# A change to a kernel

A Trainium2 kernel in raw Bass. Each change is traced through the code before it is run; then its result is given, and at the end why.

## The inputs

From the reference program:

~~~python
D_MODEL = 1024
BATCH = 1
SEQ = 512
DEPTH = 2
GRID_W = 64
CTX_LEN = 256
N_MIXERS = 2
N_FNET_LAYERS = (DEPTH + 1) // 2
N_RWKV_LAYERS = DEPTH // 2
N_VRES_LAYERS = N_RWKV_LAYERS - 1
FNET_GROUPS = 4
FNET_GROUP_DIM = D_MODEL // FNET_GROUPS
HEAD_SIZE = 64
N_HEADS = D_MODEL // HEAD_SIZE
D_DECAY_LORA = 64
D_AAA_LORA = 64
D_MV_LORA = 32
D_GATE_LORA = 128
N_DIRS = 2
N_EXPERTS = 16
D_EXPERT = 1024
CAPACITY_FACTOR = 2
NORM_EPS = 1e-6
LNX_EPS = 64e-5
HEAD_DIM = 64
N_GROUP_HEADS = 4
GROUP_WIDTH = N_GROUP_HEADS * HEAD_DIM
MIX_WIDTH = 4 * GROUP_WIDTH
MLA_Q_RANK = 256
MLA_KV_RANK = 128
MLA_NOPE = 64
MLA_ROPE = 32
MLA_V = 64
SWA_KV_HEADS = 2
SWA_WINDOW = 128
IDX_HEADS = 8
IDX_DIM = 32
DSA_TOPK = 256
FOX_HEADS = 4
D_FF = 4 * D_MODEL
ROPE_THETA = 10000.0
Q_BLOCK = 128
EPS = 1e-6
IN_WIDTH = sum(IN_SPLITS)
_drawn_inputs = setup_inputs
def setup_inputs(seed=0):
    out = dict(first_inputs(seed))
    for name, value in second_inputs(seed + 1).items():
        if name != "x":
            out[name + "_2"] = value
    return out
def setup_inputs(seed=0):
    import zlib
    import numpy as np
    out = dict(_drawn_inputs(seed))
    spreads = {}
    factors = {'ada_b': 3.033,
     'fnet_bo': 7.535,
     'rw_w1': 3.38,
     'rw_w2': 3.361,
     'rw_lnx_b': 8.0,
     'mla_q_norm_2': 8.0,
     'mla_kv_norm_2': 5.794,
     'swa_sinks_2': 8.0,
     'fox_b_f_2': 3.88}
    for name, (base, spread) in spreads.items():
        noise = np.random.default_rng([zlib.crc32(name.encode()), seed]).standard_normal(out[name].shape)
        drawn = base * np.exp(spread * noise) if base else spread * noise
        out[name] = __import__('jax').numpy.asarray(drawn.astype(out[name].dtype))
    for name, factor in factors.items():
        out[name] = (out[name] * factor).astype(out[name].dtype)
    return out
~~~

## The kernel

This version passes the check below. Parts that the changes do not touch are left out, as marked.

~~~python
import concourse.bass as bass
from concourse import mybir
from contextlib import ExitStack, contextmanager
import math
import numpy as np
D = 1024
KT = D // 128
NX, NC = 512, 256
NE = 16
CAPX, CAPC = 2 * NX // NE, 2 * NC // NE
FILL = CAPX + CAPC
HALF = 512
RING = 3
ADA_SLABS, FNET_SLABS, EXPERT_SLABS, RWKV_SLABS, LAYER_SLABS = 24, 4, 6, 10, 24
SLABS = ADA_SLABS + FNET_SLABS + 2 * NE * EXPERT_SLABS + RWKV_SLABS + 2 * LAYER_SLABS
WORK = 24 * 1024 + 256
LORA_SLAB = ADA_SLABS + FNET_SLABS + NE * EXPERT_SLABS + 7
CH, GC = 64, 4
NCH, NCX = (NX + NC) // CH, NX // CH
HEADS = 4
TOPK = 128
NEG = -1e30
F_TILES = 18
TM_W = 652
VEC = {}
# ... lines 26 to 30 left out
NVEC = _n
# ... lines 32 to 46 left out
PER = {
# ... lines 48 to 54 left out
    def __init__(self):
        self.n = 0
        self.loops = []
    def at(self, more=0):
        v = self.n + more
        for i, per in self.loops:
            v = i * per + v
        return v
def place_in(order, name):
    return order.index(name) + 1
class Side:
    def __init__(self, eng, K):
        self.eng, self.K = eng, K
        self.t = {k: Tally() for k in ("slab", "filled", "fed", "asked", "answered", "afilled", "masked", "weighted", "normalised")}
        self.bank, self.abank, self.width = 0, 0, 8
    def add(self, name):
        self.t[name].n += 1
        return 1
    def next(self, name):
        self.t[name].n += 1
        return self.t[name].at()
    def first_bank(self):
        self.bank = 0
        return self.t["filled"].at()
    def reuses(self):
        return self.bank >= self.width
    def reused(self):
        return self.t["filled"].at(1 - self.width)
    def next_bank(self):
        self.bank += 1
        return self.K.banks[(self.bank - 1) % self.width]
    def split_banks(self):
        self.bank, self.abank, self.width = 0, 0, 4
    def next_act_bank(self):
        self.abank += 1
        return self.K.banks[4 + (self.abank - 1) % 4]
    def act_reuses(self):
        return self.abank >= 4
    def act_reused(self):
        return self.t["afilled"].at(-3)
    def mask_value(self, i, no):
        return i * PER["pair"]["masked"] + no
    def group(self, order, name):
        i, per = self.pair
        return i * per[order] + (self.K.first[order] + place_in(self.K.orders[order], name))
    def slot(self):
        return self.t["slab"].n % RING
    def landed(self):
        turn = self.t["slab"]
        v = 16 * (turn.n // RING + 1)
        for i, per in turn.loops:
            v = i * (16 * per // RING) + v
        return v
    def next_slab(self):
        self.t["slab"].n += 1
        return self.K.ring[(self.t["slab"].n - 1) % RING]
    @contextmanager
    def loop(self, name, turns):
        first = {k: t.n for k, t in self.t.items()}
        with self.eng.Fori(0, turns) as i:
            for k, t in self.t.items():
                t.loops.append((i, PER[name].get(k, 0)))
            yield i
            for k, t in self.t.items():
                t.loops.pop()
                got = t.n - first[k]
                if got and got != PER[name].get(k, 0):
                    self.K.wrong.add((name, k, got))
                if got:
                    t.n = first[k] + PER[name].get(k, 0) * turns
def build(nc, slabs_d, vecs_d, tabs1_d, tabs2_d, aux_d, x_d, ctx_d, out_d, spill_d):
    f32 = mybir.dt.float32
    ALU = mybir.AluOpType
    ACT = mybir.ActivationFunctionType
    AX = mybir.AxisListType.X
    stack = ExitStack()
    with stack:
        def sb(name, shape):
            return stack.enter_context(nc.sbuf_tensor(name, shape, f32))
        def sem(name):
            return stack.enter_context(nc.semaphore(name))
# ... lines 136 to 142 left out
        work = sb("work", [128, WORK])
        ksum_t = sb("ksum_t", [128, NX])
        P = [stack.enter_context(nc.psum_tensor(f"bank{i}", [128, 512], f32)) for i in range(8)]
        slab_loaded = [sem(f"slab_loaded{s}") for s in range(RING)]
        filled_act, drained_act, masked, spilled, pe_steps, weighted, normalised = (sem(n) for n in ("filled_act", "drained_act", "masked", "spilled", "pe_steps", "weighted", "normalised"))
        slab_used, filled, drained, fed, mix_used = (sem(n) for n in ("slab_used", "filled", "drained", "fed", "mix_used"))
        asked, answered, tables_loaded, aux_loaded, stored = (sem(n) for n in ("asked", "answered", "tables_loaded", "aux_loaded", "stored"))
# ... lines 150 to 153 left out
        def vec(name):
            return vecs[:, VEC[name][0]:VEC[name][1]]
        def tab(name):
            return tabs1[:, TAB1[name][0]:TAB1[name][1]]
        def cut(whole, at, *shape):
            n = math.prod(shape)
            v = whole[:, at:at + n]
            if len(shape) == 2:
                v = v.rearrange("p (a b) -> p a b", a=shape[0])
            if len(shape) == 3:
                v = v.rearrange("p (a b c) -> p a b c", a=shape[0], b=shape[1])
            return v
        def flat(t):
            return t[:, :, :].rearrange("p a b -> p (a b)")
        ident, ones, headones = tab("ident"), tab("ones"), tab("headones")
        levels = tab("level").rearrange("p (d l c) -> p d l c", d=2, l=6)
        strict = tab("strict").rearrange("p (d c) -> p d c", d=2)
        incl = tab("incl").rearrange("p (d c) -> p d c", d=2)
        norm_g = vec("norm_g").rearrange("p (l j k) -> p l j k", l=2, j=2)
        mixes = vec("mix").rearrange("p (j k) -> p j k", j=6)
# ... lines 174 to 181 left out
        AB = cut(work, 0, 6, 4 * 512)
        htok = cut(work, 0, 6, D)
        o = 6 * D
        aff_wide, o = cut(work, o, 6, NE + 2), o + 6 * (NE + 2)
        stok, o = cut(work, o, 6, NE + 2), o + 6 * (NE + 2)
        aff = aff_wide[:, :, 0:NE]
        amax, o = cut(work, o, 6), o + 6
        affe, o = cut(work, o, 2, 6), o + 12
        affT, o = cut(work, o, 768), o + 768
        left, o = cut(work, o, 768), o + 768
        slot, o = cut(work, o, 768), o + 768
        top8, o = cut(work, o, 8), o + 8
        pickx, o = [cut(work, o + j * 4 * CAPX, 4, CAPX) for j in range(2)], o + 8 * CAPX
        pickc, o = [cut(work, o + j * 2 * CAPC, 2, CAPC) for j in range(2)], o + 4 * CAPC
        eselx, o = cut(work, o, 2 * CAPX), o + 2 * CAPX
        eselc, o = cut(work, o, 2 * CAPC), o + 2 * CAPC
        xsT, o = [cut(work, o + j * KT * 96, KT, 96) for j in range(2)], o + 2 * KT * 96
        hid, o = [cut(work, o + j * KT * 96, KT, 96) for j in range(2)], o + 2 * KT * 96
        gact, o = cut(work, o, 4, 96), o + 4 * 96
        putx, o = cut(work, o, NX), o + NX
        putc, o = cut(work, o, NC), o + NC
        gate, o = cut(work, o, 2), o + 2
        ysx, o = cut(work, o, D), o + D
        ysc, o = cut(work, o, D), o + D
        ones768, o = cut(work, o, 768), o + 768
        Rx, o = cut(work, 0, KT, NX), KT * NX
# ... lines 208 to 217 left out
        NT, MT, QB, QK, BK, AM = ([] for _ in range(6))
# ... lines 219 to 239 left out
        XX = [z.rearrange("p (x c n) -> p x c n", x=2, c=NCH) for z in (rxf[:, 0:1536], scaled[0])]
        X, XT = ([z[:, j, :, :] for z in XX] for j in range(2))
        T = MT
        NL = [rxf[:, 1536 + j * 768:1536 + (j + 1) * 768].rearrange("p (c n) -> p c n", c=NCH) for j in range(2)]
        WU = [z.rearrange("p (c n) -> p c n", c=NCH) for z in (rxf[:, 1536:3072], scaled[1])]
# ... lines 245 to 248 left out
        Z = [Zs[:, d * CH:(d + 1) * CH] for d in range(2)]
# ... lines 250 to 259 left out
        def tab2(name):
            return tabs2[:, TAB2[name][0]:TAB2[name][1]]
# ... lines 262 to 272 left out
        ring_in = flat(ring[(SLABS - 2 * LAYER_SLABS + 5) % RING])
        SS, PTs = ([z, cut(ring_in, j * HEADS * NX, HEADS, NX)] for j, z in enumerate((S, PT)))
        score, rest, keep = Fm[:, 0, :], Fm[:, 1, :], Fm[:, 2, :]
        cumk = rcf.rearrange("p (h n) -> p h n", h=HEADS)
# ... lines 277 to 280 left out
        mx, mxn, sums, esink = ([hcf[:, at + 4 * j:at + 4 * j + 4] for at in (1344, 1920)] for j in range(4))
# ... lines 282 to 284 left out
        OT = hx
        def heads(v):
            out = []
            for h in range(HEADS):
                r, r32 = 64 * (h % 2), 32 * h
                rows, rows32 = slice(r, r + 64), slice(r32, r32 + 32)
                if v == "mla":
                    out.append(([(QN, h // 2, KN, h // 2, rows), (QR, None, Fm, 16, rows32)],
                                (VA, 128 * (h // 2)), h // 2, rows))
                elif v == "swa":
                    out.append(([(Fm, 3 + h // 2, Fm, 5, rows)], (VT, 0), 2 + h // 2, rows))
                elif v == "dsa":
                    out.append(([(Fm, 6 + h // 2, Fm, 8 + h // 2, rows)], (VT, 128 + 128 * (h // 2)), 4 + h // 2, rows))
                else:
                    out.append(([(Fm, 12 + h // 2, Fm, 14 + h // 2, rows)], (VT, 384 + 128 * (h // 2)), 6 + h // 2, rows))
            return out
        SCALE = {"mla": 96 ** -0.5, "swa": 64 ** -0.5, "dsa": 64 ** -0.5, "fox": 64 ** -0.5}
        VARIANTS = ("mla", "swa", "dsa", "fox")
        ROPED = [(Fm, 3, 64), (Fm, 4, 64), (Fm, 5, 64), (Fm, 6, 64), (Fm, 7, 64), (Fm, 8, 64), (Fm, 9, 64),
                 (QR, None, 32), (Fm, 10, 32), (Fm, 11, 32), (Fm, 16, 32), (Fm, 17, 32)]
        def tile(t, j):
            return t if j is None else t[:, j, :]
        def span(v, i):
            return (128 * max(0, i - 1) if v == "swa" else 0), 128 * (i + 1)
        ATTENTION = [(v, i) for v in VARIANTS for i in range(4)]
        CHAIN = [tuple(range(NCH)), (3, 2, 1, 0) + tuple(range(NCH - 1, 3, -1))]
        BATCHES = [slice(GC * b, GC * b + GC) for b in range(3)]
        def gathers(ctx):
            return (range(0, 4), range(4, KT)) if ctx else (range(0, KT),)
        UNITS = [(d_, bi_, b_) for d_ in range(2) for bi_, b_ in enumerate(BATCHES)]
        PAIR_DVE = [("sum", 0), ("sum", 1)] + [("vt", b_) for b_ in range(3)]
        PAIR_DVE += [(n_, d_, b_) for d_, b_, _ in UNITS for n_ in ("NT", "MT")]
        PAIR_DVE += [("X0", d_, b_) for d_, b_, _ in UNITS]
        PAIR_DVE += [("XX", d_, l_, b_) for l_ in range(1, 6) for d_, b_, _ in UNITS]
        PAIR_DVE += [(n_, d_, b_) for d_, b_, _ in UNITS for n_ in ("AR", "Bc", "Y0") if b_ or n_ != "Y0"]
        PAIR_ACT = [("pre", d_, j_) for d_ in range(2) for j_ in range(4)]
        PAIR_ACT += [(n_, d_, b_) for d_, b_, _ in UNITS for n_ in ("BK", "At")]
        PAIR_ACT += [("MV", d_, b_) for d_, b_, _ in UNITS]
        PAIR_ACT += [("T", d_, l_, b_) for l_ in range(1, 6) for d_, b_, _ in UNITS]
        PAIR_ACT += [("WU", d_, b_) for d_, b_, _ in UNITS]
        def mask_no(d, l, b):
            return 6 * l + 3 * d + b + 1
        W_MIX = [(1, "w", 1, 1), (4, "a", 1, 1), (5, "g", 1, 1), (0, "r", 4, 2), (2, "k", 4, 2), (3, "v", 4, 2)]
# ... lines 328 to 345 left out
        def _(pe):
            me = Side(pe, K)
            t = me.t
            def mm(out, lhsT, rhs, k, n):
                return pe.matmul(out, lhsT, rhs, start=(k == 0), stop=(k == n - 1))
            def square_sums(parts):
                pe.wait_ge(fed, me.next("fed"))
                pe.wait_ge(drained, me.first_bank())
                for sq, n, w in parts:
                    if me.reuses():
                        pe.wait_ge(drained, me.reused())
                    b = me.next_bank()
                    for k in range(n):
                        m = mm(b[:, 0:w], ones, sq[:, k, 0:w], k, n)
                    m.then_inc(filled, me.add("filled"))
            def transposed(parts):
                if me.reuses():
                    pe.wait_ge(drained, me.reused())
                b = me.next_bank()
                for in_, rows, at in parts:
                    m = pe.transpose(b[0:in_.shape[1], at:at + rows], in_, ident[0:rows, 0:rows])
                m.then_inc(filled, me.add("filled"))
            def dense(src, segs, then=None):
                pe.wait_ge(slab_loaded[me.slot()], me.landed())
                w = me.next_slab()
                for j in range(4):
                    for h, n in segs:
                        if me.reuses():
                            pe.wait_ge(drained, me.reused())
                        b = me.next_bank()
                        for k in range(KT):
                            m = mm(b[:, 0:n], w[:, k, j * 128:(j + 1) * 128], h[:, k, :], k, KT)
                        m.then_inc(filled, me.add("filled"))
                pe.drain().then_inc(slab_used, 1)
            pe.wait_ge(tables_loaded, 64)
            pe.wait_ge(answered, 1)
            def ada_slab(n):
                pe.wait_ge(slab_loaded[me.slot()], me.landed())
                w = me.next_slab()
                for k in range(KT):
                    m = mm(P[n][0:2, :], cs[:, k, :], w[:, k, :], k, KT)
                m.then_inc(filled, me.add("filled"))
                pe.drain().then_inc(slab_used, 1)
# ... lines 389 to 402 left out
            pe.wait_ge(drained, me.first_bank())
            pe.wait_ge(slab_loaded[me.slot()], me.landed())
            w = me.next_slab()
            wf = w[:, :, :].rearrange("p a b -> p (a b)")
# ... lines 407 to 416 left out
            pe.wait_ge(drained, me.first_bank())
            pe.wait_ge(slab_loaded[me.slot()], me.landed())
            wx = me.next_slab()
            for f in range(KT):
                g, half = f // 2, f % 2
                for seg, tiles in ((0, range(0, 4)), (1, range(4, 6))):
# ... lines 423 to 426 left out
                    for part in range(2):
                        for j, tt in enumerate(tiles):
                            at = g * 512 + part * 256 + half * 128
                            if seg == 0:
                                rhs, wdt = wx[:, part * 4 + j, :], NX
                            else:
                                rhs, wdt = wf[:, 1024 + (part * 2 + j) * 256:1024 + (part * 2 + j + 1) * 256], NC
                            m = mm(b[:, 0:wdt], AB[:, tt, at:at + 128], rhs, n, 2 * len(tiles))
                            n += 1
                    m.then_inc(filled, me.add("filled"))
# ... lines 437 to 441 left out
            def moe(l, ctx):
                tiles = 6 if ctx else 4
                S_ = CAPX + CAPC if ctx else CAPX
                W = NX + NC * ctx
# ... lines 446 to 448 left out
                def htile(k, tt):
                    return hx[:, k, tt * 128:(tt + 1) * 128] if tt < 4 else hc[:, k, (tt - 4) * 128:(tt - 3) * 128]
# ... lines 451 to 457 left out
                for tt in range(tiles):
                    for half in range(2):
                        transposed([(htile(4 * half + j, tt), 128, 128 * j) for j in range(4)])
                pe.wait_ge(fed, me.next("fed"))
                transposed([(aff[:, tt, :], 128, 128 * tt) for tt in range(4)])
# ... lines 463 to 468 left out
                for tt in range(tiles):
                    m = pe.transpose(b[:, tt * NE:(tt + 1) * NE], slot[0:NE, tt * 128:(tt + 1) * 128], ident[0:NE, 0:NE])
                m.then_inc(filled, me.add("filled"))
                pe.wait_ge(fed, me.next("fed"))
                pe.wait_ge(drained, me.first_bank())
                def bank():
                    pe.wait_ge(drained, me.reused())
                    return me.next_bank()
                def slab():
                    pe.wait_ge(slab_loaded[me.slot()], me.landed())
                    return me.next_slab()
                with me.loop("expert_ctx" if ctx else "expert", NE // 2):
                    for j in range(2):
                        for fs in gathers(ctx):
                            b = bank()
                            for q, f in enumerate(fs):
                                cols = slice(f * 128, (f + 1) * 128)
                                for tt in range(4):
                                    m = mm(b[:, q * S_:q * S_ + CAPX], htok[:, tt, cols], pickx[j][:, tt, :], tt, 4)
                                if ctx:
                                    for tt in range(2):
                                        m = mm(b[:, q * S_ + CAPX:(q + 1) * S_], htok[:, 4 + tt, cols], pickc[j][:, tt, :], tt, 2)
                            m.then_inc(filled, me.add("filled"))
                    b = bank()
                    for j in range(2):
                        for tt in range(4):
                            m = mm(b[0:CAPX, j:j + 1], pickx[j][:, tt, :], affe[:, j, tt:tt + 1], tt, 4)
                    m.then_inc(filled, me.add("filled"))
                    if ctx:
                        b = bank()
                        for j in range(2):
                            for tt in range(2):
                                m = mm(b[CAPX:S_, j:j + 1], pickc[j][:, tt, :], affe[:, j, 4 + tt:5 + tt], tt, 2)
                        m.then_inc(filled, me.add("filled"))
                    mm(bank()[:, 0:NX], eselx[0:NE, :], slot[0:NE, 0:NX], 0, 1).then_inc(filled, me.add("filled"))
                    if ctx:
                        mm(bank()[0:2 * CAPC, 0:NC], eselc[0:NE, :], slot[0:NE, NX:W], 0, 1).then_inc(filled, me.add("filled"))
                    for j in range(2):
                        pe.wait_ge(fed, me.next("fed"))
                        for _ in range(4):
                            w = slab()
                            b = bank()
                            for m4 in range(4):
                                for k in range(KT):
                                    m = mm(b[:, m4 * FILL:(m4 + 1) * FILL], w[:, k, m4 * 128:(m4 + 1) * 128], xsT[j][:, k, :], k, KT)
                            m.then_inc(filled, me.add("filled"))
                            pe.drain().then_inc(slab_used, 1)
                    me.add("fed")
                    for half in range(2):
                        for j in range(2):
                            if half == 0:
                                pe.wait_ge(fed, me.next("fed"))
                            w = slab()
                            b = bank()
                            for k in range(KT):
                                m = mm(b[0:S_, :], hid[j][:, k, 0:S_], w[:, k, :], k, KT)
                            m.then_inc(filled, me.add("filled"))
                            pe.drain().then_inc(slab_used, 1)
                    for half in range(2):
                        pe.wait_ge(fed, me.next("fed"))
                        for f in range(4 * half, 4 * half + 4):
                            mm(bank()[:, :], ysx[:, f * 128:(f + 1) * 128], putx, 0, 1).then_inc(filled, me.add("filled"))
                            if ctx and f % 2:
                                b = bank()
                                for q in range(2):
                                    m = mm(b[:, q * NC:(q + 1) * NC], ysc[0:2 * CAPC, (f - 1 + q) * 128:(f + q) * 128], putc[0:2 * CAPC, :], 0, 1)
                                m.then_inc(filled, me.add("filled"))
                pe.wait_ge(drained, me.first_bank())
            moe(0, True)
            square_sums([(sqx, KT, NX), (sqc, KT, NC)])
            pe.wait_ge(slab_loaded[me.slot()], me.landed())
            lora = me.next_slab()
            for j, what, mt, ns in W_MIX:
                segs = [(256, NX)] if what in "rg" else [(256, NX), (0, NC)]
                for half in range(ns):
                    if what in "wag":
                        w, first = lora, 128 * "wag".index(what)
                    else:
                        pe.wait_ge(slab_loaded[me.slot()], me.landed())
                        w, first = me.next_slab(), 0
                    pe.wait_ge(drained, me.first_bank())
                    banks = {(m4, at): me.next_bank() for m4 in range(mt) for at, _ in segs}
                    for k in range(KT):
# ... lines 552 to 558 left out
                        if k < KT - 1:
                            m.then_inc(mix_used, 1)
                    if what not in "wav":
                        pe.drain().then_inc(slab_used, 1)
            pe.wait_ge(slab_loaded[me.slot()], me.landed())
            me.next_slab()
            K.first = {"dve": t["filled"].n, "act": t["afilled"].n}
            K.orders = {"dve": PAIR_DVE, "act": PAIR_ACT}
            two = (slice(0, 64), slice(64, 128))
            def heads2(out, lhsT, rhs, k=0, n=1):
                for r in two:
                    m = pe.matmul(out[r], lhsT[r], rhs[r], start=(k == 0), stop=(k == n - 1))
                return m
            def turn2(out, in_):
                lower, upper = two
                pe.transpose(out[lower], in_[lower], eye2[lower])
                return pe.matmul(out[upper], in_[upper], eye2[upper], start=True, stop=True)
            with me.loop("pair", KT) as i:
# ... lines 577 to 591 left out
                for d in range(2):
                    rows = two[d]
                    for lhsT, rhs in ((w2p, HW), (a2p, HA)):
                        for a, n in ((0, NC), (NC, NX)):
                            if me.act_reuses():
                                pe.wait_ge(drained_act, me.act_reused())
                            mm(me.next_act_bank()[:, 0:n], lhsT[rows, :], rhs[rows, a:a + n], 0, 1).then_inc(filled_act, me.add("afilled"))
                for d in range(2):
                    pe.wait_ge(fed, me.next("fed"))
# ... lines 601 to 728 left out
            with me.loop("layer", 2):
# ... lines 730 to 732 left out
                for sl in range(5):
                    pe.wait_ge(slab_loaded[me.slot()], me.landed())
                    w = me.next_slab()
                    for j in range(4 if sl < 4 else 2):
# ... lines 737 to 742 left out
                    if sl < 4:
                        pe.drain().then_inc(slab_used, 1)
                pe.wait_ge(slab_loaded[me.slot()], me.landed())
                w5 = me.next_slab()
                for ww, c0, n in ((w, 256, 256), (w5, 0, TM_W - 256)):
# ... lines 748 to 790 left out
                    mm(b[:, :], tab2(f"rot{d}"), tile(tl, j), 0, 1).then_inc(filled, me.add("filled"))
# ... lines 792 to 803 left out
                def scores(v, i):
                    k0, k1 = span(v, i)
                    q = slice(128 * i, 128 * i + 128)
                    if v == "dsa" and i > 0:
                        for h in range(8):
                            rows = slice(32 * (h % 4), 32 * (h % 4) + 32)
                            pe.wait_ge(drained, me.reused())
                            mm(me.next_bank()[:, 0:k1], Fm[rows, 10 + h // 4, q], Fm[rows, 17, 0:k1], 0, 1).then_inc(filled, me.add("filled"))
                    for parts, _, _, _ in heads(v):
                        for qt, qj, kt_, kj, rows in parts:
                            if me.reuses():
                                pe.wait_ge(drained, me.reused())
                            b = me.next_bank()
                            mm(b[:, 0:k1 - k0], tile(qt, qj)[rows, q], tile(kt_, kj)[rows, k0:k1], 0, 1).then_inc(filled, me.add("filled"))
                scores(*ATTENTION[0])
                scores(*ATTENTION[1])
# ... lines 820 to 850 left out
                pe.wait_ge(drained, me.first_bank())
                for half in range(2):
                    banks = [me.next_bank() for _ in range(4)]
                    for kg in range(4):
                        pe.wait_ge(slab_loaded[me.slot()], me.landed())
                        w = me.next_slab()
                        for j in range(4):
# ... lines 858 to 864 left out
        def _(act):
            me = Side(act, K)
            t = me.t
            def root(x):
                act.wait_ge(asked, me.next("asked"))
                act.activation(x, x, ACT.Sqrt)
                act.drain().then_inc(answered, me.add("answered"))
# ... lines 872 to 875 left out
            def moe(l, ctx):
                tiles = 6 if ctx else 4
                S_ = CAPX + CAPC if ctx else CAPX
                root(rstd[:, 0:NX + NC * ctx])
                act.wait_ge(asked, me.next("asked"))
                act.activation(aff[:, 0:tiles, :], aff[:, 0:tiles, :], ACT.Exp)
                act.drain().then_inc(answered, me.add("answered"))
                me.first_bank()
                with me.loop("expert_ctx" if ctx else "expert", NE // 2):
                    me.bank += 2 * len(gathers(ctx)) + (4 if ctx else 2)
                    for _ in range(4):
                        b, _ = me.next_bank(), me.next_bank()
                        act.wait_ge(asked, me.next("asked"))
                        act.activation(gact[:, :, 0:S_], b[:, 0:4 * FILL].rearrange("p (a b) -> p a b", a=4)[:, :, 0:S_], ACT.Silu)
                        act.drain().then_inc(answered, me.add("answered"))
            moe(0, True)
            root(rstd)
            act.wait_ge(asked, me.next("asked"))
            act.dma_start(spill_d, rxf).then_inc(spilled, 16)
# ... lines 895 to 959 left out
                def exponentials(u):
                    v, i = ATTENTION[u]
                    n = span(v, i)[1] - span(v, i)[0]
                    act.wait_ge(asked, me.next("asked"))
                    for h in range(HEADS):
                        act.activation(SS[u % 2][:, h, 0:n], SS[u % 2][:, h, 0:n], ACT.Exp, bias=mxn[u % 2][:, h:h + 1], accum_out=sums[u % 2][:, h:h + 1])
                    if v == "swa":
                        act.activation(esink[u % 2], esink[u % 2], ACT.Exp)
                    act.drain().then_inc(answered, me.add("answered"))
# ... lines 969 to 985 left out
        def _(v):
            me = Side(v, K)
            t = me.t
            def pass_on():
                v.memset(cell, 0.0)
            def tt(out, a, b, op):
                v.tensor_tensor(out, a, b, op)
            def ts(out, a, s1, op0, s2=None, op1=None):
                if op1 is None:
                    v.tensor_scalar(out, a, s1, None, op0)
                else:
                    v.tensor_scalar(out, a, s1, s2, op0, op1)
            def stt(out, a, s, b, op0, op1):
                v.scalar_tensor_tensor(out, a, s, b, op0, op1)
            def bc(x, *shape):
                return x.to_broadcast(list(shape))
            def inverse_roots(parts, root, eps):
                at = 0
                for w, n in parts:
                    v.wait_ge(filled, me.next("filled"))
                    b = me.next_bank()
                    ts(root[:, at:at + w], b[:, 0:w], 1.0 / n, ALU.mult, eps, ALU.add)
                    v.drain().then_inc(drained, 1)
                    at += w
                v.drain().then_inc(asked, me.add("asked"))
                v.wait_ge(answered, me.next("answered"))
                v.reciprocal(root[:, 0:at], root[:, 0:at])
                v.drain()
# ... lines 1014 to 1031 left out
            def modulated(l, which):
                return lambda k, j: (mod[:, l, 3 * which + 1, k, j:j + 1], mod[:, l, 3 * which, k, j:j + 1])
# ... lines 1034 to 1085 left out
            def moe(l, ctx):
                tiles = 6 if ctx else 4
                S_ = CAPX + CAPC if ctx else CAPX
                W = NX + NC * ctx
# ... lines 1090 to 1106 left out
                v.drain()
                tt(af, af, bc(am.unsqueeze(2), 128, tiles, NE), ALU.mult)
                v.drain().then_inc(fed, me.add("fed"))
                for tile_ in range(tiles):
                    for half in range(2):
                        v.wait_ge(filled, me.next("filled"))
                        b = me.next_bank()
                        v.tensor_copy(htok[:, tile_, half * 512:(half + 1) * 512], b[:, :])
                        v.drain().then_inc(drained, 1)
                v.wait_ge(filled, me.next("filled"))
# ... lines 1117 to 1125 left out
                v.tensor_copy(left[0:NE, 0:W], affT[0:NE, 0:W])
                for a, n, cap, first in ((0, NX, CAPX, 0.0), (NX, NC, CAPC, float(CAPX)))[:1 + ctx]:
                    part = left[0:NE, a:a + n]
                    for _ in range(cap // 8):
# ... lines 1130 to 1133 left out
                v.drain()
                ts(left[0:NE, 0:W], left[0:NE, 0:W], -1.0, ALU.is_equal)
                v.drain()
                for a, n, first in ((0, NX, 0.0), (NX, NC, float(CAPX)))[:1 + ctx]:
                    v.tensor_tensor_scan(slot[0:NE, a:a + n], ones768[0:NE, a:a + n], left[0:NE, a:a + n], first, ALU.mult, ALU.add)
                v.drain()
                tt(slot[0:NE, 0:W], slot[0:NE, 0:W], left[0:NE, 0:W], ALU.mult)
                v.drain()
                ts(slot[0:NE, 0:W], slot[0:NE, 0:W], -1.0, ALU.add)
                v.drain().then_inc(fed, me.add("fed"))
                v.wait_ge(filled, me.next("filled"))
                b = me.next_bank()
                v.tensor_copy(stok[:, 0:tiles, 0:NE], b[:, 0:tiles * NE].rearrange("p (t e) -> p t e", e=NE))
                v.drain().then_inc(drained, 1)
                v.memset(aff_wide[:, :, NE:NE + 2], 0.0)
                v.memset(stok[:, :, NE:NE + 2], -1.0)
                v.drain()
                def picks(first):
                    for j in range(2):
                        tt(pickx[j][:, :, :], bc(tab("iota_row")[:, 0:CAPX].unsqueeze(1), 128, 4, CAPX),
                           bc(stok[:, 0:4, bass.ds(first + j, 1)], 128, 4, CAPX), ALU.is_equal)
                        if ctx:
                            tt(pickc[j][:, :, :], bc(tab("iota_row")[:, CAPX:CAPX + CAPC].unsqueeze(1), 128, 2, CAPC),
                               bc(stok[:, 4:6, bass.ds(first + j, 1)], 128, 2, CAPC), ALU.is_equal)
                            v.tensor_copy(eselc[0:NE, j * CAPC:(j + 1) * CAPC], bc(ident[0:NE, bass.ds(first + j, 1)], NE, CAPC))
                        v.tensor_copy(eselx[0:NE, j * CAPX:(j + 1) * CAPX], bc(ident[0:NE, bass.ds(first + j, 1)], NE, CAPX))
                        v.tensor_copy(affe[:, j, 0:tiles].unsqueeze(2), aff_wide[:, 0:tiles, bass.ds(first + j, 1)])
                    v.drain().then_inc(fed, me.add("fed"))
                if not ctx:
                    for j in range(2):
                        v.memset(xsT[j][:, :, CAPX:FILL], 0.0)
                picks(0)
                me.first_bank()
                with me.loop("expert_ctx" if ctx else "expert", NE // 2) as e:
                    for j in range(2):
                        for fs in gathers(ctx):
                            v.wait_ge(filled, me.next("filled"))
                            b = me.next_bank()
                            v.tensor_copy(xsT[j][:, fs[0]:fs[-1] + 1, 0:S_], b[:, 0:len(fs) * S_].rearrange("p (a b) -> p a b", a=len(fs)))
                            v.drain().then_inc(drained, 1)
                        v.drain().then_inc(fed, me.add("fed"))
                    v.wait_ge(filled, me.next("filled"))
                    v.tensor_copy(gate[0:CAPX, :], me.next_bank()[0:CAPX, 0:2])
                    v.drain().then_inc(drained, 1)
                    if ctx:
                        v.wait_ge(filled, me.next("filled"))
                        v.tensor_copy(gate[CAPX:S_, :], me.next_bank()[CAPX:S_, 0:2])
                        v.drain().then_inc(drained, 1)
                    v.wait_ge(filled, me.next("filled"))
                    ts(putx, me.next_bank()[:, 0:NX], tab("iota_col")[:, 0:1], ALU.is_equal)
                    v.drain().then_inc(drained, 1)
                    if ctx:
                        v.wait_ge(filled, me.next("filled"))
                        ts(putc[0:2 * CAPC, :], me.next_bank()[0:2 * CAPC, 0:NC], tab("iota_col")[0:2 * CAPC, 1:2], ALU.is_equal)
                        v.drain().then_inc(drained, 1)
                    picks(e * 2 + 2)
                    for j in range(2):
                        for half in range(2):
                            v.wait_ge(filled, me.next("filled"))
                            me.next_bank()
                            v.wait_ge(filled, me.next("filled"))
                            bu = me.next_bank()
                            pass_on()
                            v.drain().then_inc(asked, me.add("asked"))
                            v.wait_ge(answered, me.next("answered"))
                            tt(hid[j][:, 4 * half:4 * half + 4, 0:S_], gact[:, :, 0:S_], bu[:, 0:4 * FILL].rearrange("p (a b) -> p a b", a=4)[:, :, 0:S_], ALU.mult)
                            v.drain().then_inc(drained, 2)
                        v.drain().then_inc(fed, me.add("fed"))
                    for half in range(2):
                        cols = slice(half * 512, (half + 1) * 512)
                        for j in range(2):
                            v.wait_ge(filled, me.next("filled"))
                            b = me.next_bank()
                            ts(ysx[j * CAPX:(j + 1) * CAPX, cols], b[0:CAPX, :], gate[0:CAPX, j:j + 1], ALU.mult)
                            if ctx:
                                ts(ysc[j * CAPC:(j + 1) * CAPC, cols], b[CAPX:S_, :], gate[CAPX:S_, j:j + 1], ALU.mult)
                            v.drain().then_inc(drained, 1)
                        v.drain().then_inc(fed, me.add("fed"))
                    for f in range(KT):
                        v.wait_ge(filled, me.next("filled"))
                        b = me.next_bank()
                        stt(resx[:, f, :], b[:, :], mod[:, l, 5, f, 0:1], resx[:, f, :], ALU.mult, ALU.add)
                        v.drain().then_inc(drained, 1)
                        if ctx and f % 2:
                            v.wait_ge(filled, me.next("filled"))
# ... lines 1219 to 1228 left out
            def shifted(k):
                g = hxg[:, k, :, :]
                src, dst, edge = [
                    ((slice(None), slice(0, 63)), (slice(None), slice(1, 64)), (slice(None), slice(0, 1))),
                    ((slice(None), slice(1, 64)), (slice(None), slice(0, 63)), (slice(None), slice(63, 64))),
                    ((slice(0, 7), slice(None)), (slice(1, 8), slice(None)), (slice(0, 1), slice(None))),
                    ((slice(1, 8), slice(None)), (slice(0, 7), slice(None)), (slice(7, 8), slice(None)))][k // 2]
                tt(dxg[:, dst[0], dst[1]], g[:, src[0], src[1]], g[:, dst[0], dst[1]], ALU.subtract)
                ts(dxg[:, edge[0], edge[1]], g[:, edge[0], edge[1]], -1.0, ALU.mult)
                c = hc[:, k, :]
                s, d, e = ((slice(0, NC - 1), slice(1, NC), slice(0, 1)) if k < KT // 2 else
                           (slice(1, NC), slice(0, NC - 1), slice(NC - 1, NC)))
                tt(dc[:, d], c[:, s], c[:, d], ALU.subtract)
                ts(dc[:, e], c[:, e], -1.0, ALU.mult)
            stream = 0
            v.drain().then_inc(asked, me.add("asked"))
            for j, what, mt, ns in W_MIX:
                for half in range(ns):
                    me.first_bank()
                    for k in range(KT):
# ... lines 1249 to 1476 left out
            with me.loop("layer", 2) as l:
# ... lines 1478 to 1544 left out
                def weights(u):
                    v.wait_ge(answered, me.next("answered"))
                    if ATTENTION[u][0] == "swa":
                        tt(sums[u % 2], sums[u % 2], esink[u % 2], ALU.add)
                        v.drain()
                    v.reciprocal(sums[u % 2], sums[u % 2])
                    v.drain().then_inc(weighted, 1)
                def logits(u):
                    va, i = ATTENTION[u]
                    S = SS[u % 2]
# ... lines 1555 to 1699 left out
        half = d // 2
# ... lines 1701 to 1720 left out
    def seq(T):
        m = np.arange(T)
        a = 2 * np.pi * (np.outer(m, m) % T) / T
        r = 1.0 / math.sqrt(T * 256)
        both = np.stack([np.cos(a) * r, -np.sin(a) * r])
        return both.reshape(2, T // 128, 128, T).transpose(2, 0, 1, 3).reshape(128, -1)
# ... lines 1727 to 1730 left out
def lay_out(i):
# ... lines 1732 to 1736 left out
    def add(w):
        nonlocal n
        k, cols = w.shape
        for c in range(0, cols, 512):
            part = w[:, c:c + 512]
            slabs[n].reshape(128, 8, 512)[:, 0:k // 128, 0:part.shape[1]] = part.reshape(k // 128, 128, -1).transpose(1, 0, 2)
            n += 1
    def moe(l):
        for e in range(0, NE, 2):
            for j in range(2):
                for h in range(2):
                    add(g["moe_wg"][l, e + j][:, 512 * h:512 * h + 512])
                    add(g["moe_wu"][l, e + j][:, 512 * h:512 * h + 512])
            for h in range(2):
                for j in range(2):
                    add(g["moe_wd"][l, e + j][:, 512 * h:512 * h + 512])
# ... lines 1753 to 1769 left out
    cols = [np.arange(e - s, e) for s, e in zip(sizes, ends)]
    (acq, ackv, akr, bq, bk, bv, cq, ck, cv, cqi, cki, cw, dq, dk, dv, df) = cols
    swap = np.concatenate([np.arange(64 * h, 64 * h + 64) for h in (0, 2, 1, 3)])
    order = np.concatenate([acq, ackv, bq[swap], bk, cq, ck, cqi, dq, dk, np.tile(akr, 4), np.tile(cki, 4), bv, cv, dv, cw, df])
# ... lines 1774 to 1788 left out
    def tiles(v):
        return v.reshape(-1, 128).T
    def rows(v):
        return np.broadcast_to(v.reshape(1, -1), (128, v.size))
    parts = {
# ... lines 1794 to 1807 left out
def kernel(**inputs):
# ... lines 1809 to 1814 left out
    args = [nc.dram_tensor(name, a.shape, _mybir.dt.from_np(a.dtype), kind="ExternalInput").ap() for name, a in arrays.items()]
    out = nc.dram_tensor("outT", (D, NX), _mybir.dt.float32, kind="ExternalOutput").ap()
    spill = nc.dram_tensor("spill", (128, KT * NX), _mybir.dt.float32, kind="Internal").ap()
# ... lines 1818 to 1821 left out
~~~

## The check

Each version is built for the chip and then run in the instruction-level simulator with its race detector on. The run must end, and the outputs must be finite and agree with the reference within bounds. A version can fail by a data race, a semaphore race, a deadlock, NaN or inf, wrong values, a read of memory that it has not written, or a refusal by the build. The simulator fills memory that was never written with NaN and refuses most reads of bytes that still belong to an earlier tile. The race detector takes semaphore waits and drains, with what follows from them, as order. Queue order serves between TensorE's matmuls and transposes, except in the row-tile case below; on another engine it does not order a compute instruction's write after an earlier compute instruction's read, whatever the distance. It also counts as data races, when nothing orders them, two engines on one PSUM bank and 32-partition quadrant, reads included; two matmuls from different row tiles of one tiling mode into one bank and quadrant; and two Pool instructions in which different Q7 cores both read or both write the same 16 partitions, the cores being counted from each operand's start partition. A wait on an engine's compute instruction covers its earlier compute instructions. Most reads of SBUF or PSUM bytes last written under another tensor's name are refused, padding included.

## Change 1, to the kernel above

~~~diff
--- before.py
+++ after.py
@@ -191,8 +191,10 @@
         left, o = cut(work, o, 768), o + 768
         slot, o = cut(work, o, 768), o + 768
         top8, o = cut(work, o, 8), o + 8
-        pickx, o = [cut(work, o + j * 4 * CAPX, 4, CAPX) for j in range(2)], o + 8 * CAPX
-        pickc, o = [cut(work, o + j * 2 * CAPC, 2, CAPC) for j in range(2)], o + 4 * CAPC
+        pickx, o = cut(work, o, 4, 2 * CAPX), o + 8 * CAPX
+        pickc, o = cut(work, o, 2, 2 * CAPC), o + 4 * CAPC
+        xtok, o = cut(work, o, D), o + D
+        ctok, o = cut(work, o, D // 2), o + D // 2
         eselx, o = cut(work, o, 2 * CAPX), o + 2 * CAPX
         eselc, o = cut(work, o, 2 * CAPC), o + 2 * CAPC
         xsT, o = [cut(work, o + j * KT * 96, KT, 96) for j in range(2)], o + 2 * KT * 96
@@ -309,8 +311,6 @@
         ATTENTION = [(v, i) for v in VARIANTS for i in range(4)]
         CHAIN = [tuple(range(NCH)), (3, 2, 1, 0) + tuple(range(NCH - 1, 3, -1))]
         BATCHES = [slice(GC * b, GC * b + GC) for b in range(3)]
-        def gathers(ctx):
-            return (range(0, 4), range(4, KT)) if ctx else (range(0, KT),)
         UNITS = [(d_, bi_, b_) for d_ in range(2) for bi_, b_ in enumerate(BATCHES)]
         PAIR_DVE = [("sum", 0), ("sum", 1)] + [("vt", b_) for b_ in range(3)]
         PAIR_DVE += [(n_, d_, b_) for d_, b_, _ in UNITS for n_ in ("NT", "MT")]
@@ -478,33 +478,43 @@
                     pe.wait_ge(slab_loaded[me.slot()], me.landed())
                     return me.next_slab()
                 with me.loop("expert_ctx" if ctx else "expert", NE // 2):
-                    for j in range(2):
-                        for fs in gathers(ctx):
-                            b = bank()
-                            for q, f in enumerate(fs):
-                                cols = slice(f * 128, (f + 1) * 128)
-                                for tt in range(4):
-                                    m = mm(b[:, q * S_:q * S_ + CAPX], htok[:, tt, cols], pickx[j][:, tt, :], tt, 4)
-                                if ctx:
-                                    for tt in range(2):
-                                        m = mm(b[:, q * S_ + CAPX:(q + 1) * S_], htok[:, 4 + tt, cols], pickc[j][:, tt, :], tt, 2)
-                            m.then_inc(filled, me.add("filled"))
+                    for half in range(2):
+                        b = bank()
+                        for tt in range(4):
+                            m = mm(b[:, :], pickx[:, tt, :], htok[:, tt, half * 512:(half + 1) * 512], tt, 4)
+                        m.then_inc(filled, me.add("filled"))
+                    if ctx:
+                        b = bank()
+                        for half in range(2):
+                            for tt in range(2):
+                                m = mm(b[half * 64:half * 64 + 64, :], pickc[:, tt, :], htok[:, 4 + tt, half * 512:(half + 1) * 512], tt, 2)
+                        m.then_inc(filled, me.add("filled"))
                     b = bank()
                     for j in range(2):
                         for tt in range(4):
-                            m = mm(b[0:CAPX, j:j + 1], pickx[j][:, tt, :], affe[:, j, tt:tt + 1], tt, 4)
+                            out = b[0:CAPX, j:j + 1] if ctx else b[j * CAPX:(j + 1) * CAPX, 0:1]
+                            m = mm(out, pickx[:, tt, j * CAPX:(j + 1) * CAPX], affe[:, j, tt:tt + 1], tt, 4)
+                        if ctx:
+                            for tt in range(2):
+                                m = mm(b[CAPX:S_, j:j + 1], pickc[:, tt, j * CAPC:(j + 1) * CAPC], affe[:, j, 4 + tt:5 + tt], tt, 2)
+                    if ctx:
+                        m = mm(b[0:2 * CAPC, NC:2 * NC], eselc[0:NE, :], slot[0:NE, NX:W], 0, 1)
                     m.then_inc(filled, me.add("filled"))
+                    mm(bank()[:, 0:NX], eselx[0:NE, :], slot[0:NE, 0:NX], 0, 1).then_inc(filled, me.add("filled"))
+                    pe.wait_ge(fed, me.next("fed"))
+                    for half in range(2):
+                        b = bank()
+                        for q in range(4):
+                            m = pe.transpose(b[:, q * 128:(q + 1) * 128], xtok[:, half * 512 + q * 128:half * 512 + (q + 1) * 128], ident)
+                        m.then_inc(filled, me.add("filled"))
                     if ctx:
                         b = bank()
-                        for j in range(2):
-                            for tt in range(2):
-                                m = mm(b[CAPX:S_, j:j + 1], pickc[j][:, tt, :], affe[:, j, 4 + tt:5 + tt], tt, 2)
+                        for f in range(KT):
+                            rows = slice(f // 4 * 64, f // 4 * 64 + 64)
+                            m = pe.transpose(b[:, f * 64:(f + 1) * 64], ctok[rows, f % 4 * 128:(f % 4 + 1) * 128], ident[rows, rows])
                         m.then_inc(filled, me.add("filled"))
-                    mm(bank()[:, 0:NX], eselx[0:NE, :], slot[0:NE, 0:NX], 0, 1).then_inc(filled, me.add("filled"))
-                    if ctx:
-                        mm(bank()[0:2 * CAPC, 0:NC], eselc[0:NE, :], slot[0:NE, NX:W], 0, 1).then_inc(filled, me.add("filled"))
+                    pe.wait_ge(fed, me.next("fed"))
                     for j in range(2):
-                        pe.wait_ge(fed, me.next("fed"))
                         for _ in range(4):
                             w = slab()
                             b = bank()
@@ -519,10 +529,13 @@
                             if half == 0:
                                 pe.wait_ge(fed, me.next("fed"))
                             w = slab()
-                            b = bank()
+                            if ctx or j == 0:
+                                b = bank()
+                            rows = slice(0, S_) if ctx else slice(j * CAPX, (j + 1) * CAPX)
                             for k in range(KT):
-                                m = mm(b[0:S_, :], hid[j][:, k, 0:S_], w[:, k, :], k, KT)
-                            m.then_inc(filled, me.add("filled"))
+                                m = mm(b[rows, :], hid[j][:, k, 0:S_], w[:, k, :], k, KT)
+                            if ctx or j:
+                                m.then_inc(filled, me.add("filled"))
                             pe.drain().then_inc(slab_used, 1)
                     for half in range(2):
                         pe.wait_ge(fed, me.next("fed"))
@@ -882,7 +895,7 @@
                 act.drain().then_inc(answered, me.add("answered"))
                 me.first_bank()
                 with me.loop("expert_ctx" if ctx else "expert", NE // 2):
-                    me.bank += 2 * len(gathers(ctx)) + (4 if ctx else 2)
+                    me.bank += 8 if ctx else 6
                     for _ in range(4):
                         b, _ = me.next_bank(), me.next_bank()
                         act.wait_ge(asked, me.next("asked"))
@@ -1150,10 +1163,10 @@
                 v.drain()
                 def picks(first):
                     for j in range(2):
-                        tt(pickx[j][:, :, :], bc(tab("iota_row")[:, 0:CAPX].unsqueeze(1), 128, 4, CAPX),
+                        tt(pickx[:, :, j * CAPX:(j + 1) * CAPX], bc(tab("iota_row")[:, 0:CAPX].unsqueeze(1), 128, 4, CAPX),
                            bc(stok[:, 0:4, bass.ds(first + j, 1)], 128, 4, CAPX), ALU.is_equal)
                         if ctx:
-                            tt(pickc[j][:, :, :], bc(tab("iota_row")[:, CAPX:CAPX + CAPC].unsqueeze(1), 128, 2, CAPC),
+                            tt(pickc[:, :, j * CAPC:(j + 1) * CAPC], bc(tab("iota_row")[:, CAPX:CAPX + CAPC].unsqueeze(1), 128, 2, CAPC),
                                bc(stok[:, 4:6, bass.ds(first + j, 1)], 128, 2, CAPC), ALU.is_equal)
                             v.tensor_copy(eselc[0:NE, j * CAPC:(j + 1) * CAPC], bc(ident[0:NE, bass.ds(first + j, 1)], NE, CAPC))
                         v.tensor_copy(eselx[0:NE, j * CAPX:(j + 1) * CAPX], bc(ident[0:NE, bass.ds(first + j, 1)], NE, CAPX))
@@ -1165,27 +1178,39 @@
                 picks(0)
                 me.first_bank()
                 with me.loop("expert_ctx" if ctx else "expert", NE // 2) as e:
-                    for j in range(2):
-                        for fs in gathers(ctx):
-                            v.wait_ge(filled, me.next("filled"))
-                            b = me.next_bank()
-                            v.tensor_copy(xsT[j][:, fs[0]:fs[-1] + 1, 0:S_], b[:, 0:len(fs) * S_].rearrange("p (a b) -> p a b", a=len(fs)))
-                            v.drain().then_inc(drained, 1)
-                        v.drain().then_inc(fed, me.add("fed"))
-                    v.wait_ge(filled, me.next("filled"))
-                    v.tensor_copy(gate[0:CAPX, :], me.next_bank()[0:CAPX, 0:2])
-                    v.drain().then_inc(drained, 1)
+                    for half in range(2):
+                        v.wait_ge(filled, me.next("filled"))
+                        v.tensor_copy(xtok[:, half * 512:(half + 1) * 512], me.next_bank()[:, :])
+                        v.drain().then_inc(drained, 1)
                     if ctx:
                         v.wait_ge(filled, me.next("filled"))
-                        v.tensor_copy(gate[CAPX:S_, :], me.next_bank()[CAPX:S_, 0:2])
+                        v.tensor_copy(ctok, me.next_bank()[:, :])
                         v.drain().then_inc(drained, 1)
+                    v.drain().then_inc(fed, me.add("fed"))
+                    v.wait_ge(filled, me.next("filled"))
+                    b = me.next_bank()
+                    if ctx:
+                        v.tensor_copy(gate[0:S_, :], b[0:S_, 0:2])
+                        ts(putc[0:2 * CAPC, :], b[0:2 * CAPC, NC:2 * NC], tab("iota_col")[0:2 * CAPC, 1:2], ALU.is_equal)
+                    else:
+                        v.tensor_copy(gate[:, 0:1], b[:, 0:1])
+                    v.drain().then_inc(drained, 1)
                     v.wait_ge(filled, me.next("filled"))
                     ts(putx, me.next_bank()[:, 0:NX], tab("iota_col")[:, 0:1], ALU.is_equal)
                     v.drain().then_inc(drained, 1)
+                    for half in range(2):
+                        v.wait_ge(filled, me.next("filled"))
+                        b = me.next_bank()[:, :].rearrange("p (f s) -> p f s", f=4)
+                        for j in range(2):
+                            v.tensor_copy(xsT[j][:, 4 * half:4 * half + 4, 0:CAPX], b[:, :, j * CAPX:(j + 1) * CAPX])
+                        v.drain().then_inc(drained, 1)
                     if ctx:
                         v.wait_ge(filled, me.next("filled"))
-                        ts(putc[0:2 * CAPC, :], me.next_bank()[0:2 * CAPC, 0:NC], tab("iota_col")[0:2 * CAPC, 1:2], ALU.is_equal)
+                        b = me.next_bank()[:, :].rearrange("p (f s) -> p f s", f=KT)
+                        for j in range(2):
+                            v.tensor_copy(xsT[j][:, :, CAPX:S_], b[:, :, j * CAPC:(j + 1) * CAPC])
                         v.drain().then_inc(drained, 1)
+                    v.drain().then_inc(fed, me.add("fed"))
                     picks(e * 2 + 2)
                     for j in range(2):
                         for half in range(2):
@@ -1201,12 +1226,15 @@
                         v.drain().then_inc(fed, me.add("fed"))
                     for half in range(2):
                         cols = slice(half * 512, (half + 1) * 512)
-                        for j in range(2):
+                        if not ctx:
+                            v.wait_ge(filled, me.next("filled"))
+                            ts(ysx[:, cols], me.next_bank()[:, :], gate[:, 0:1], ALU.mult)
+                            v.drain().then_inc(drained, 1)
+                        for j in range(2 * ctx):
                             v.wait_ge(filled, me.next("filled"))
                             b = me.next_bank()
                             ts(ysx[j * CAPX:(j + 1) * CAPX, cols], b[0:CAPX, :], gate[0:CAPX, j:j + 1], ALU.mult)
-                            if ctx:
-                                ts(ysc[j * CAPC:(j + 1) * CAPC, cols], b[CAPX:S_, :], gate[CAPX:S_, j:j + 1], ALU.mult)
+                            ts(ysc[j * CAPC:(j + 1) * CAPC, cols], b[CAPX:S_, :], gate[CAPX:S_, j:j + 1], ALU.mult)
                             v.drain().then_inc(drained, 1)
                         v.drain().then_inc(fed, me.add("fed"))
                     for f in range(KT):
~~~

### Trace

1. Hunks in order.
- Layout: `pickx`, `pickc` become single tiles `[4, 128]` and `[2, 64]`; new `xtok` (1024 words) and `ctok` (512 words) in `work`; later offsets move.
- `gathers` removed.
- PE expert loop: gather now has picks stationary and `htok` moving; ctx gather, gate and `putc` fills regrouped; new transposes of `xtok`, `ctok`; `fed` waits moved.
- PE down-projection: for non-ctx, both experts share one bank.
- ACT: bank skip becomes 8 or 6.
- DVE `picks`: column slices of the merged tiles.
- DVE loop: copies to `xtok`, `ctok`, `gate`, `putc`, `xsT`, with new `fed` points.
- DVE `ysx`: one 128-row multiply for non-ctx.

2. Space. CAPX = 64, CAPC = 32, D = 1024. Offsets: 6144 + 216 + 6 + 12 + 2304 + 8 = 8690 up to `pickx`; + 512 + 128 = 9330; + 1024 + 512 = 10866; `eselx`, `eselc` reach 11058; `xsT`, `hid` 14130; `gact` 14514; `putx`, `putc` 15282; `gate` 15284; `ysx`, `ysc` 17332; `ones768` 18100. `WORK` is 24832 words, so it fits. `cut(work, o, 4, 2 * CAPX)` takes 512 words, which equals `8 * CAPX`.

3. Does every loop still match the hidden `PER` counts, which the diff leaves alone? `filled`, ctx: before, 4 gathers + 2 gates + `putx` + `putc` = 8; after, 2 + 1 + 1 + 1 + 2 + 1 = 8. Then 8 up-projections, 4 down and 12 scatters: 32 either way. Non-ctx: before, 2 + 1 + 1 + 8 + 4 + 8 = 24; after, 2 + 1 + 1 + 2 + 8 + 2 + 8 = 24. Equal.

4. ACT's bank position: 8 fills precede the first `gact` in ctx and 6 in non-ctx, matching `me.bank += 8 if ctx else 6`. The eight up-projection banks then pair as before.

5. `fed` per trip. DVE: after `ctok` (1), after `xsT` (2), `picks` (3), `hid` (4, 5), `ysx` (6, 7). PE: wait before the transposes (1), wait before the up-projection (2), `me.add("fed")` (3), two in half 0 (4, 5), two before the scatters (6, 7). Seven and seven, in the same order. Is there a cycle? PE issues gate and `putx` fills before its first wait, while DVE reaches fed 1 after only the gather fills. Both proceed.

6. Bank reuse: `bank()` waits for the drain eight fills back. DVE drains in fill order: gathers, gate, `putx`, transposes, `drained` 2 per `hid` half, then down and scatter. Non-ctx down now has one fill and one drain per half. The counts agree at trip 0, trip 3 and trip 7, since each trip adds 32 or 24 to both sides.

7. Overwrites. `picks(e * 2 + 2)` rewrites `pickx`, `pickc`, `eselx`, `affe` after DVE has waited for the transposes' fills, and a wait on a later PE instruction covers the earlier gathers. `xtok` is rewritten in the next trip after waiting for that trip's gather fill, which follows the old transposes. `xsT` is rewritten after the `hid` fills, hence after its readers. These orders hold.

8. Gather groups. Main: one group of four matmuls into `b[:, :]`, M = 128, N = 512, exactly a bank. Context: `b[half * 64:half * 64 + 64, :]` puts half 0 in quadrants 0 and 1 and half 1 in quadrants 2 and 3, with K = 128 each. A `first_mm` of half 1 cannot clear half 0's bits; the Trainium skill's PSUM page makes the zero region bank × written quadrants. All rows of the bank are written before `v.tensor_copy(ctok, ...)`.

9. Gate bank in ctx: columns 0 and 1 on rows 0–63, rows 64–95, then `b[0:2 * CAPC, NC:2 * NC]` from `eselc[0:NE, :]`. The groups follow one another, each finished before the next starts, so cleared bits harm no partial sum. The K = 16 matmul and the K = 128 ones both occupy array rows from 0 and are not two row tiles of one mode. DVE reads `b[0:S_, 0:2]` (96 rows, all written) and the 64-row right half. Nothing is unwritten there.

10. Transposes of `xtok`: `in_` is 128 × 128 with `ident`, four outputs of 128 columns into one bank, K = 128. All use the full row span, so queue order serves.

11. Transposes of `ctok`:
`rows = slice(f // 4 * 64, f // 4 * 64 + 64)`
`m = pe.transpose(b[:, f * 64:(f + 1) * 64], ctok[rows, ...], ident[rows, rows])`
For f = 0 to 3 the operands lie in partitions 0–63, and for f = 4 to 7 in 64–127. K is 64 and M is 128. So f = 3 is row tile (0, 0) and f = 4 is row tile (64, 0) of the same 64-row mode. Both outputs cover all 128 partitions of the single `b`: columns 192–255 and 256–319 of one 2 KiB bank, every quadrant.

12. Does something order f = 3 before f = 4? One `bank()` precedes the loop over `KT`. Only the last transpose has `then_inc(filled, ...)`. No wait or drain lies between them. The skill's PSUM page says two TensorE writes from different row tiles of one tiling mode into one bank × quadrant raise a collision, and the tensor-engine page has tiles in distinct row groups running concurrently. Disjoint columns give no relief, since the conflict is by bank and quadrant. Queue order is not accepted across row tiles either. This is a data race.

13. Contrast in the printed code: `heads2` and `turn2` also use two 64-row tiles, but write `out[r]` and `out[lower]`, `out[upper]`, hence different quadrants. Step 11 lacks that separation.

14. Remaining places. Non-ctx gate and down outputs, `b[j * CAPX:(j + 1) * CAPX, ...]`, use separate quadrants with K = 128; `gate[:, 0:1]` covers 128 rows. `xsT` columns 64–95 are memset for non-ctx. For ctx `b` viewed as (8, 64) gives each expert 32 columns, matching `pickc`. No fault found.

15. Weighing: counts, space and values agree. The `ctok` transposes run in the first trip of `moe(0, True)` on every schedule, with two row tiles writing one bank and the same quadrants unordered. Whether the builder objects to a transpose starting at partition 64 is not shown by the printed lines. The forecast is a data race reported as a PSUM conflict between TensorE writes.

Verdict before the run: it fails with a data race (chance of passing: 6 in 100).

### Result

The version failed with a data race.

~~~text
PsumBankConflict: PSUM bank conflict (core 0): PE WRITE(bank7) and the earlier PE WRITE(bank7) both use PSUM bank 7, partitions 0-31, and nothing orders them: the earlier instruction is PE instruction #738 and engine PE is only synchronized with PE instructions through #712. PSUM collision: two Tensor Engine matmuls from different row tiles (stationary operands at SBUF partitions 0 and 64, tiling mode 64x128) write the same PSUM bank quadrant (partitions 0-127 and 0-127) without ordering. The PE array runs different row tiles of one tiling mode concurrently; on trn2 this is NRT error 1004 (PSUM_COLLISION) at 4 or more fp32 columns per matmul and silently wrong sums at 1-2 columns.
Prior Instruction I-830 :  PE Matmult out=[dt.float32@bank7_set+192:[[512, 128], [1, 64]]] in=[dt.float32@tabs1_sb_set:[[2338, 64], [1, 64]], dt.float32@work_set+10738:[[24832, 64], [1, 128]]] start_tensor_calc=True stop_tensor_calc=True is_transpose=True tile_size=(64, 128) tile_position=(0, 0) 
Current Instruction I-831 :  PE Matmult out=[dt.float32@bank7_set+256:[[512, 128], [1, 64]]] in=[dt.float32@tabs1_sb_set+149696:[[2338, 64], [1, 64]], dt.float32@work_set+1599602:[[24832, 64], [1, 128]]] start_tensor_calc=True stop_tensor_calc=True is_transpose=True tile_size=(64, 128) tile_position=(64, 0) 
~~~

## Trying a fix

Steps 11 and 12 found it. I-830 is f = 3 (`work` 10354 + 384 = 10738, bank7+192); I-831 is f = 4 (64 × 24832 + 10354 = 1599602, bank7+256). The repair needs one row tile: transpose all 128 `ctok` rows per column block, then regroup on DVE.

~~~diff
--- before.py
+++ after.py
@@ -510,7 +510,6 @@
                     if ctx:
                         b = bank()
-                        for f in range(KT):
-                            rows = slice(f // 4 * 64, f // 4 * 64 + 64)
-                            m = pe.transpose(b[:, f * 64:(f + 1) * 64], ctok[rows, f % 4 * 128:(f % 4 + 1) * 128], ident[rows, rows])
+                        for q in range(4):
+                            m = pe.transpose(b[:, q * 128:(q + 1) * 128], ctok[:, q * 128:(q + 1) * 128], ident)
                         m.then_inc(filled, me.add("filled"))
                     pe.wait_ge(fed, me.next("fed"))
@@ -1207,7 +1206,9 @@
                     if ctx:
                         v.wait_ge(filled, me.next("filled"))
-                        b = me.next_bank()[:, :].rearrange("p (f s) -> p f s", f=KT)
-                        for j in range(2):
-                            v.tensor_copy(xsT[j][:, :, CAPX:S_], b[:, :, j * CAPC:(j + 1) * CAPC])
+                        b = me.next_bank()[:, :].rearrange("p (q s) -> p q s", q=4)
+                        for half in range(2):
+                            for j in range(2):
+                                at = half * 64 + j * CAPC
+                                v.tensor_copy(xsT[j][:, 4 * half:4 * half + 4, CAPX:S_], b[:, :, at:at + CAPC])
                         v.drain().then_inc(drained, 1)
                     v.drain().then_inc(fed, me.add("fed"))
~~~

Each `ctok` transpose now has K = 128, so no two row tiles meet in the bank. Block q yields feature tile q in columns 0–63 and tile 4 + q in columns 64–127, which the four DVE copies place accordingly. Fills, drains, `fed` and space stay as traced. The new risk is a swapped column; the larger one is a fault behind the first, perhaps in the regrouped gate bank or the shared down-projection bank. Chance of passing: 88 in 100.

The patched version passed the check.

The run confirms that four full-height `ctok` transposes, regrouped by four DVE copies, pass; the patched version was not run on a chip. The patch cures the fault: no second row tile remains, so no added order is needed. One row tile was a choice and not the only repair: a drain between the fourth and fifth transposes would have ordered the two row tiles, and separate banks would have kept them apart. It gives up no part of the change and keeps the fill, drain and `fed` counts. The two hunks depend on each other and were tested together. The printed lines show no other such place.

## Why change 1 failed

The deciding rule comes from the message and the Trainium skill's PSUM page: different row tiles of one tiling mode may not write one bank and quadrant unordered. Before the change, the context gather used all 128 partitions of `htok` and `pickc` and gave the `xsT` layout directly, with no transposes in the expert loop.

A chip would be harmed too: the skill gives error 1004 at four or more columns, and these writes have 64. A chip was not run.

The trace in hindsight. Steps 11 and 12 decided it: they name the pair of transposes that the message reports.

The recounts hold: `ctok` starts at 10354 and the layout recounted in step 2 ends at word 18100 of `work`. Fills are 32 and 24 per trip, and `fed` is seven on each side.

The doubt in step 15 about a transpose starting at partition 64 is settled for the build and simulator: I-831 was built and reached. The patched version keeps the layout, fill counts and `fed` order of steps 2 to 10, and the check accepts them. The match with the hidden `PER` in step 3 rested on the totals being unchanged.

To carry over. When a change packs several TensorE transposes or matmuls from different row tiles of one tiling mode (here operands on different partition halves; 32-row tiles count too) into one PSUM bank, check whether their outputs share a quadrant; if so, look for a drain or wait between the row tiles, since neither queue order nor disjoint columns separates them. Operands that span all the partitions avoid the second row tile altogether.
